# A change to a kernel

A Trainium2 kernel in raw Bass. Each change is traced through the code before it is run; then its result is given, and at the end why.

## The inputs

From the reference program:

~~~python
D_MODEL = 1024
BATCH = 1
SEQ = 512
DEPTH = 2
N_MIXERS = 2
HEAD_DIM = 64
N_Q_HEADS = D_MODEL // HEAD_DIM
N_KV_HEADS = N_Q_HEADS // 4
GROUP = N_Q_HEADS // N_KV_HEADS
ROT_DIM = HEAD_DIM // 4
ROPE_THETA = 500000.0
WINDOW = 128
BLOCK = 128
IDX_HEADS = 8
IDX_DIM = 64
IDX_ROT_DIM = IDX_DIM // 4
TOPK_MAX = 256
D_FF = 4 * D_MODEL
EPS = 1e-6
N_A = (DEPTH + 1) // 2
N_B = DEPTH // 2
QD = N_Q_HEADS * HEAD_DIM
KVD = N_KV_HEADS * HEAD_DIM
A_IN = QD + 2 * KVD
B_SPLITS = [QD, QD + KVD, QD + 2 * KVD, QD + 2 * KVD + IDX_HEADS * IDX_DIM,
            QD + 2 * KVD + IDX_HEADS * IDX_DIM + IDX_DIM]
B_IN = B_SPLITS[-1] + IDX_HEADS
kernel_name = "hybrid_swa_sink_dsa_trunk"
_drawn_inputs = setup_inputs
def setup_inputs(seed: int = 0) -> dict:
    key = jax.random.key(seed)
    ks = jax.random.split(key, 10)
    f32 = jnp.float32
    x = jax.random.normal(ks[0], (BATCH, SEQ, D_MODEL), f32)
    positions = jnp.broadcast_to(jnp.arange(SEQ, dtype=jnp.int32)[None, :], (BATCH, SEQ))
    norm_gains = 1.0 + 0.05 * jax.random.normal(ks[1], (DEPTH, 4, D_MODEL), f32)
    w_mlp_up = jax.random.normal(ks[2], (DEPTH, D_MODEL, D_FF), f32) * D_MODEL ** -0.5
    w_mlp_down = jax.random.normal(ks[3], (DEPTH, D_FF, D_MODEL), f32) * D_FF ** -0.5
    a_w_in = jax.random.normal(ks[4], (N_A, D_MODEL, A_IN), f32) * D_MODEL ** -0.5
    a_w_out = jax.random.normal(ks[5], (N_A, QD, D_MODEL), f32) * QD ** -0.5
    a_sinks = 0.5 * jax.random.normal(ks[6], (N_A, N_Q_HEADS), f32)
    b_w_in = jax.random.normal(ks[7], (N_B, D_MODEL, B_IN), f32) * D_MODEL ** -0.5
    b_w_out = jax.random.normal(ks[8], (N_B, QD, D_MODEL), f32) * QD ** -0.5
    return {"x": x, "positions": positions, "norm_gains": norm_gains,
            "w_mlp_up": w_mlp_up, "w_mlp_down": w_mlp_down,
            "a_w_in": a_w_in, "a_w_out": a_w_out, "a_sinks": a_sinks,
            "b_w_in": b_w_in, "b_w_out": b_w_out}
def setup_inputs(seed=0):
    import zlib
    import numpy as np
    out = dict(_drawn_inputs(seed))
    spreads = {}
    factors = {'a_sinks': 2.935}
    for name, (base, spread) in spreads.items():
        noise = np.random.default_rng([zlib.crc32(name.encode()), seed]).standard_normal(out[name].shape)
        drawn = base * np.exp(spread * noise) if base else spread * noise
        out[name] = __import__('jax').numpy.asarray(drawn.astype(out[name].dtype))
    for name, factor in factors.items():
        out[name] = (out[name] * factor).astype(out[name].dtype)
    return out
~~~

## The kernel

This version passes the check below. Parts that the changes do not touch are left out, as marked.

~~~python
import concourse.bass as bass
from concourse import mybir
from contextlib import ExitStack
P = 128
D, SEQ, DEPTH = 1024, 512, 2
NH, NKV, HD = 16, 4, 64
GROUP = NH // NKV
FF = 4 * D
IDX_HEADS, IDX_DIM = 8, 64
TOPK = min(256, SEQ // 4)
EPS = 1e-6
KT = D // P
# ... lines 13 to 19 left out
UNIT = 4 * 512
# ... lines 21 to 24 left out
IDX_COLS = 88
# ... lines 26 to 41 left out
AT = counts()
# ... lines 43 to 45 left out
STEPS = [(layer, i, g) for layer in range(2) for i in range(NB) for g in range(NKV)]
# ... lines 47 to 64 left out
def hybrid_trunk(nc, x, positions, gains, w_up, w_down, a_in, a_out, sinks, b_in, b_out, consts, out):
# ... lines 66 to 68 left out
    with ctx:
        def sb(name, shape, dt=f32):
            return ctx.enter_context(nc.sbuf_tensor(name, shape, dt))
        def sem(name):
            return ctx.enter_context(nc.semaphore(name))
        xT = sb("xT", [P, KT, SEQ])
        in_hi, in_lo = sb("in_hi", [P, KT, SEQ], f32r), sb("in_lo", [P, KT, SEQ], f32r)
# ... lines 76 to 90 left out
        ones = sb("ones", [P, P])
# ... lines 92 to 94 left out
        banks = [ctx.enter_context(nc.psum_tensor(f"bank{i}", [P, 512], f32)) for i in range(8)]
        ident, rot_t, inv_freq = const[:, 0:P], const[:, P:2 * P], const[:, 2 * P:2 * P + 1]
# ... lines 97 to 124 left out
        half_used = sem("half_used")
        tile_done, tile_out = sem("tile_done"), sem("tile_out")
        gains_t, gains_out = sem("gains_t"), sem("gains_out")
        x_t, x_ready = sem("x_t"), sem("x_ready")
        in_hi_done, in_lo_done = sem("in_hi_done"), sem("in_lo_done")
        sq_done, sq_added, sq_zero = sem("sq_done"), sem("sq_added"), sem("sq_zero")
        ssq_done, ms_done, rstd_done = sem("ssq_done"), sem("ms_done"), sem("rstd_done")
        diag_done, rb_done, rb_out = sem("diag_done"), sem("rb_done"), sem("rb_out")
# ... lines 133 to 154 left out
        NORM = {"in0": 0, "post0": 1, "mlp0": 2, "mlp_post0": 3, "qi": 4, "post1": 5, "mlp1": 6, "mlp_post1": 7}
# ... lines 156 to 163 left out
        def o_place(t, N):
            _, i, g = STEPS[N]
# ... lines 166 to 175 left out
        def _(sp):
            def load(u, src, it=0, d_it=0):
                slot = u % 2
                dst = w_raw[:, slot, :].rearrange("p (k n) -> p k n", k=4)
                if u >= 2:
                    sp.wait_ge(w_lo_done, it * d_it + (u - 1))
                for a in range(2):
                    sp.dma_start(dst[64 * a:64 * a + 64], src(a)).then_inc(w_in[slot], 16)
# ... lines 184 to 186 left out
            for j in range(NB):
                sp.dma_start(x_rows[:, j, :], x[j * P:(j + 1) * P, :]).then_inc(x_in, 16)
            def load_out(name, w):
                u0 = AT[name][0]
# ... lines 191 to 196 left out
            def load_mlp(layer):
                u0 = AT[f"mlp{layer}"][0]
                def quarter(q, it):
                    for j in range(MLP_UNITS):
                        g, h = (j % 4) // 2, j % 2
                        if j < 4:
                            rows, cols = slice(512 * h, 512 * h + 512), bass.ds(q * 1024 + 512 * g, 512)
                            w = w_up[layer]
                        else:
                            rows, cols = bass.ds(q * 1024 + 512 * h, 512), slice(512 * g, 512 * g + 512)
                            w = w_down[layer]
                        v = w[rows, cols].rearrange("(k p) n -> p k n", p=P)
                        load(u0 + j, lambda a: v[64 * a:64 * a + 64], it, MLP_UNITS)
# ... lines 210 to 221 left out
            sp.wait_ge(w_lo_done, u - 1)
            sp.dma_start(dst[:, :, 0:IDX_DIM], b_in[:, c0:c0 + IDX_DIM].rearrange("(k p) n -> p k n", p=P)).then_inc(w_in[u % 2], 16)
# ... lines 224 to 230 left out
            for half in range(2):
                for j in range(NB):
                    sp.wait_ge(out_v, half * NB + j + 1)
                    sp.dma_start(out[j * P:(j + 1) * P, half * 512:half * 512 + 512],
                                 out_rows[:, j, half * 512:half * 512 + 512]).then_inc(out_in, 16)
            sp.wait_ge(out_in, 16 * 2 * NB)
        @block.gpsimd
        def _(pool):
            nc.gpsimd.memset(band[:], 0.0).then_inc(setup_g, 1)
            nc.gpsimd.memset(ones[:], 1.0).then_inc(setup_g, 1)
# ... lines 241 to 245 left out
            def norm_sums(n):
                if n:
                    pool.wait_ge(ssq_done, n)
                if n == NORM["post1"]:
# ... lines 250 to 259 left out
            def rope_first(name, m):
                R = ROPE_AT[name] + m
                rows = IDX_COLS if name == "ki" else P
# ... lines 263 to 274 left out
            for layer in range(DEPTH):
                norm_sums(NORM[("in0", "qi")[layer]])
                pool.wait_ge(cs_done, 2 * layer + 2)
                if layer:
                    for m in range(4):
                        rope_first("qi", m)
                    for m in range(4):
                        rope_add("qi", m)
# ... lines 283 to 294 left out
                norm_sums(NORM[f"post{layer}"])
                norm_sums(NORM[f"mlp{layer}"])
                pool.wait_ge(upd, (2 * layer + 1) * KT)
                nc.gpsimd.memset(y, 0.0).then_inc(y_zero, 1)
                norm_sums(NORM[f"mlp_post{layer}"])
        @block.scalar
        def _(act):
# ... lines 302 to 308 left out
            def split(u, done, heads=False, cols=UNIT, it=0, d_it=0):
                slot = u % 2
                act.wait_ge(w_in[slot], it * (16 * d_it) + 32 * (u // 2 + 1))
                unit_free(u, done)
                if heads:
                    s = w_raw[:, slot, :].rearrange("p (k a r c) -> p k a r c", k=4, a=2, r=4)
                    d = w_hi[:, slot, :].rearrange("p (k r a c) -> p k r a c", k=4, a=2, r=4)
                    for a in range(2):
                        last = nc.scalar.activation(d[:, :, :, a, :], s[:, :, a, :, :], ACT.Copy)
                else:
                    last = nc.scalar.activation(w_hi[:, slot, 0:cols], w_raw[:, slot, 0:cols], ACT.Copy)
                last.then_inc(w_hi_done, 1)
            def feed(n, pre, layer, which, k):
                act.wait_ge(x_ready, n * KT + k + 1)
                nc.scalar.activation(in_hi[:, k, :], xT[:, k, :], ACT.Copy, scale=gain(layer, which, k)).then_inc(in_hi_done, 1)
            def square(norm, src, k):
                if k >= 2:
                    act.wait_ge(sq_added, norm * (KT - 1) + k - 1)
                elif norm:
                    act.wait_ge(ssq_done, norm)
                nc.scalar.activation(sq[:, k % 2, :], src, ACT.Square).then_inc(sq_done, 1)
            def rb_copy(pre, norm):
                act.wait_ge(rb_done, norm + 1)
                nc.scalar.activation(rb[:], banks[rb_bank(norm)][:], ACT.Copy).then_inc(rb_out, 1)
            def copy_raw(name, m):
# ... lines 334 to 337 left out
                rows = IDX_COLS if name == "ki" else P
                nc.scalar.activation(raw[0:rows, R % 4, :], banks[T % 8][0:rows, :], ACT.Copy).then_inc(raw_out, 1)
# ... lines 340 to 344 left out
            def hi_v(name, m):
                V = V_AT[name] + m
                act.wait_ge(vt_done, V + 1)
                bank = banks[(AT[name][1] + 10 + m) % 8]
                nc.scalar.activation(v_place(v_hi, m), bank[:].rearrange("p (j a c) -> p j a c", j=NB, a=2),
# ... lines 350 to 366 left out
            def pt_high(K):
# ... lines 368 to 370 left out
                nc.scalar.activation(pt_hi[:, K % PT_PLACES, :], banks[att_bank(K >= PT_AT[16], 4 + K % 2)][:], ACT.Copy).then_inc(pt_hi_done, 1)
            def o_high(N):
                act.wait_ge(pv_done, PT_AT[N + 1])
                nc.scalar.activation(o_place(in_hi, N), banks[att_bank(N >= 16, 6 + (N // 2) % 2)][:].rearrange("p (r n) -> p r n", r=GROUP),
                                     ACT.Copy).then_inc(o_hi_done, 1)
            def attention(layer):
                base = 16 * layer
                for j in range(19):
# ... lines 379 to 388 left out
                    for c in range(2):
                        for K in blocks_of(base, j - 1, c, c + 1):
                            pt_high(K)
                        if j < 16:
# ... lines 393 to 399 stand in the diff
                        for f in fs:
# ... lines 401 to 408 stand in the diff
                        sp(j)
                    if not (last and layer):
# ... lines 411 to 417 stand in the diff
                for k in range(KT):
                    act.wait_ge(tile_out, t0 + MLP_TILES * (QUARTERS - 1) + 8 + k + 1)
                    square(NORM[f"mlp_post{layer}"], y[:, k, :], k)
            def feed_all(name, n, layer, which):
# ... lines 422 to 431 stand in the diff
            nc.scalar.activation(cos_arg, ang, ACT.Abs).then_inc(trig, 1)
            act.wait_ge(trig, 2)
            nc.scalar.activation(cos[:], cos_arg, ACT.Sin, bias=half_pi, scale=-1.0).then_inc(trig, 1)
            for layer in range(DEPTH):
# ... lines 436 to 441 stand in the diff
                    uk, tk, _ = AT["ki"]
                    split(uq + 1, (tile_done, tq))
                    feed_all("qi", 2, 1, 0)
                    act.wait_ge(setup_v, SETUP_OPS + 1)
                    split(uk, (half_used, gq + 1), cols=KT * IDX_COLS)
                    rb_copy(2, NORM["qi"])
                    for m in range(4):
                        copy_raw("qi", m)
                    split(u0, (tile_done, tq + 4), heads=True)
                    split(u0 + 1, (tile_done, tk + 1), heads=True)
                    for m in range(4):
                        hi_rope("qi", m)
                    copy_raw("ki", 0)
                    hi_rope("ki", 0)
                    act.wait_ge(rope_hi, ROPE_AT["ki"] + 1)
                    act.wait_ge(rope_lo, ROPE_AT["ki"] + 1)
# ... lines 458 to 464 stand in the diff
                        hi_rope(name, m)
                    for m in (range(4 * g, 4 * g + 4) if g < 2 else (9,)):
                        copy_raw(name, m)
                    if g == 1 or not layer and g == 0:
                        split(u0 + 2 * g + 3, (tile_done, t0 + 4 * g + 4), heads=g < 1)
                    if layer and g == 0:
                        for X in range(8 * (NB - 1)):
                            if X == 8:
                                split(u0 + 3, (tile_done, t0 + 4), heads=True)
# ... lines 474 to 477 left out
                            nc.scalar.activation(relu[:, X % 2, 0:W], banks[idx_bank(X)][:, 0:W], ACT.Relu).then_inc(idx_relu, 1)
# ... lines 479 to 483 left out
                split(u0 + 7, (tile_done, t0 + 12))
                u0, t0, g0 = AT[f"out{layer}"]
                for g in range(OUT_GROUPS):
                    split(u0 + 2 * g + 2, (half_used, g0 + g + 1))
                    for k in range(4 * g, 4 * g + 4):
                        act.wait_ge(tile_out, t0 + k + 1)
# ... lines 490 to 496 stand in the diff
            def split(u, done, heads=False, cols=UNIT, it=0, d_it=0):
                slot = u % 2
                dve.wait_ge(w_hi_done, it * d_it + (u + 1))
                if heads:
                    s = w_raw[:, slot, :].rearrange("p (k a r c) -> p k a r c", k=4, a=2, r=4)
                    h = w_hi[:, slot, :].bitcast(f32).rearrange("p (k r a c) -> p k r a c", k=4, a=2, r=4)
                    d = w_lo[:, slot, :].rearrange("p (k r a c) -> p k r a c", k=4, a=2, r=4)
                    for a in range(2):
                        last = nc.vector.tensor_tensor(d[:, :, :, a, :], s[:, :, a, :, :], h[:, :, :, a, :], ALU.subtract)
                else:
                    last = nc.vector.tensor_tensor(w_lo[:, slot, 0:cols], w_raw[:, slot, 0:cols],
                                                   w_hi[:, slot, 0:cols].bitcast(f32), ALU.subtract)
                last.then_inc(w_lo_done, 1)
            def feed_lo(n, layer, which, k):
                dve.wait_ge(in_hi_done, n * KT + k + 1)
                nc.vector.scalar_tensor_tensor(out=in_lo[:, k, :], in0=xT[:, k, :], scalar=gain(layer, which, k),
                                               in1=in_hi[:, k, :].bitcast(f32), op0=ALU.mult,
                                               op1=ALU.subtract).then_inc(in_lo_done, 1)
            def stats(norm):
                dve.wait_ge(ssq_done, norm + 1)
                nc.vector.tensor_scalar(ms, banks[ssq_bank(norm)][:, 0:NB], 1.0 / D, EPS, ALU.mult, ALU.add).then_inc(ms_done, 1)
                dve.wait_ge(rstd_done, norm + 1)
                for j in range(NB):
                    nc.vector.tensor_scalar(diag[:, j, :], ident, rstd[:, j:j + 1], None, ALU.mult).then_inc(diag_done, 1)
            def update(norm, n, layer, which, nxt, u=None):
                dve.wait_ge(rb_done, norm + 1)
                for k in range(KT + 1):
                    if k < KT:
                        if k >= 2:
                            dve.wait_ge(x_ready, n * KT + k - 1)
                        nc.vector.scalar_tensor_tensor(out=tmp_a[:, k % 2, :], in0=y[:, k, :], scalar=gain(layer, which, k),
                                                       in1=banks[rb_bank(norm)][:], op0=ALU.mult, op1=ALU.mult).then_inc(upd, 1)
                    if k and nxt:
                        feed_lo(n, *nxt, k - 1)
                    if k == 4 and nxt:
                        split(u, None)
                    if k < KT:
                        dve.wait_ge(upd, (n - 1) * KT + k + 1)
                        nc.vector.tensor_tensor(xT[:, k, :], xT[:, k, :], tmp_a[:, k % 2, :], ALU.add).then_inc(x_ready, 1)
# ... lines 536 to 539 left out
            def rope_turned(name, m):
                T, R = AT[name][1] + m, ROPE_AT[name] + m
                rows = IDX_COLS if name == "ki" else P
# ... lines 543 to 545 left out
                nc.vector.tensor_tensor(turned[0:rows, R % 2, :], banks[T % 8][0:rows, :], sin_r[0:rows], ALU.mult).then_inc(tile_out, 1)
            def rope_add(name, m):
                R = ROPE_AT[name] + m
                rows = IDX_COLS if name == "ki" else P
# ... lines 550 to 558 left out
            def rope_tiles(name, ms, between):
                last = None
                for m in ms:
# ... lines 562 to 564 left out
                    if last is not None:
                        rope_low(name, last)
                    last = m
                rope_low(name, last)
            def masked(N, r):
# ... lines 570 to 582 left out
                nc.vector.tensor_tensor_reduce(out=probs[:, s, r, 0:W], in0=banks[att_bank(layer, r)][:, 0:W], in1=mask, scale=-SCALE,
# ... lines 584 to 606 left out
            def pt_low(K):
                dve.wait_ge(pt_hi_done, K + 1)
                nc.vector.tensor_tensor(pt_lo[:, K % PT_PLACES, :], banks[att_bank(K >= PT_AT[16], 4 + K % 2)][:], pt_hi[:, K % PT_PLACES, :].bitcast(f32),
                                        ALU.subtract).then_inc(pt_lo_done, 1)
            def o_low(N):
                pair = N // 2
                dve.wait_ge(o_hi_done, pair + 1)
                nc.vector.tensor_tensor(o_place(in_lo, N), banks[att_bank(N >= 16, 6 + pair % 2)][:].rearrange("p (r n) -> p r n", r=GROUP),
                                        o_place(in_hi, N).bitcast(f32), ALU.subtract).then_inc(o_lo_done, 1)
# ... lines 616 to 654 left out
            def index_scores(u):
                dve.wait_ge(wi_t, 1)
                nc.vector.tensor_scalar(wi[:], banks[AT["ki"][1] % 8][:, 0:NB * IDX_COLS].rearrange(
                    "p (j c) -> p j c", j=NB)[:, :, WI_AT:WI_AT + IDX_HEADS], IDX_SCALE, None, ALU.mult).then_inc(wi_out, 1)
                dve.wait_ge(wi_out, 1)
                for X in range(8 * (NB - 1)):
# ... lines 661 to 663 left out
                    if X == 8:
                        split(u, None, heads=True)
# ... lines 666 to 676 left out
                    nc.vector.tensor_tensor(v, v, own, ALU.add).then_inc(top_v, 1)
                top_n[0] += NB - 1
                top_wait()
# ... lines 680 to 686 stand in the diff
                        dve.wait_ge(act_hi_done, it * HID + (h0 + f + 1))
                        nc.vector.tensor_tensor(act_lo[:, f, :], tmp_b[:, f % 3, :], act_hi[:, f, :].bitcast(f32),
                                                ALU.subtract).then_inc(act_lo_done, 1)
                    def hidden(f):
                        dve.wait_ge(tile_done, it * MLP_TILES + (t0 + f + 1))
                        nc.vector.tensor_tensor(tmp_a[:, f % 2, :], banks[(t0 + f) % 8][:], rb[:], ALU.mult).then_inc(tile_out, 1)
                        dve.wait_ge(tile_out, it * MLP_TILES + (t0 + f + 1))
                        if not (isinstance(it, int) and it * HID + h0 + f < 3):
                            dve.wait_ge(act_lo_done, it * HID + (h0 + f - 2))
                        nc.vector.scalar_tensor_tensor(out=tmp_b[:, f % 3, :], in0=tmp_a[:, f % 2, :], scalar=0.0,
                                                       in1=tmp_a[:, f % 2, :], op0=ALU.max, op1=ALU.mult).then_inc(relu2, 1)
                    def down(k):
# ... lines 699 to 710 stand in the diff
                        if f % 4:
                            low(f - 1)
                    low(7)
                    sp(5)
                    sp(6)
                    dve.wait_ge(y_zero, layer + 1)
                    dve.wait_ge(tile_out, it * MLP_TILES + (t0 + 8))
                    for k in range(4):
                        down(k)
                    sp(7)
                    if not (last and layer):
                        sp(8)
                    for k in range(4, 8):
# ... lines 724 to 730 stand in the diff
            nc.vector.memset(half_neg, -0.5).then_inc(setup_v, 1)
            nc.vector.memset(small[:, 12:13], PI / 2).then_inc(setup_v, 1)
            nc.vector.memset(ceiling, -NEG).then_inc(setup_v, 1)
# ... lines 734 to 736 left out
            nc.vector.tensor_copy(gT[:], banks[7][:, 0:DEPTH * 4 * KT]).then_inc(gains_out, 1)
            dve.wait_ge(gains_out, 1)
            for k in range(KT + 1):
                if k < KT:
                    dve.wait_ge(x_t, k + 1)
                    nc.vector.tensor_copy(xT[:, k, :], banks[x_bank(k)][:]).then_inc(x_ready, 1)
                if k:
# ... lines 744 to 750 stand in the diff
            dve.wait_ge(small_in, 32)
            n = [0]
            def link(ins):
# ... lines 754 to 758 left out
            link(nc.vector.tensor_scalar(ang, ang, inv_freq, None, ALU.mult))
            link(nc.vector.tensor_scalar(turns, ang, 1.0 / (2 * PI), ROUND, ALU.mult, ALU.add))
            link(nc.vector.tensor_scalar(turns, turns, -ROUND, None, ALU.add))
# ... lines 762 to 772 stand in the diff
                else:
# ... lines 774 to 781 stand in the diff
                    split(u0 + 1, None, heads=True)
                    rope_tiles("qi", range(4), None)
                    rope_turned("ki", 0)
# ... lines 785 to 792 stand in the diff
                else:
                    split(u0 + 3, None, heads=True)
                split(u0 + 4, None)
                rope_tiles(name, range(4), between)
                split(u0 + 5, None)
                if layer:
                    for _ in range(5):
                        top_round((1, 2))
                split(u0 + 6, None)
                rope_tiles(name, range(4, 8), between)
                def scaled_v(m):
                    R = ROPE_AT[name] + 10 + m
                    dve.wait_ge(tile_done, t0 + 10 + m + 1)
                    dve.wait_ge(rope_lo, R - 4 + 1)
                    nc.vector.tensor_tensor(roped[:, R % 4, :], banks[(t0 + 10 + m) % 8][:], rb[:], ALU.mult).then_inc(v_scaled, 1)
# ... lines 808 to 815 left out
                for m in range(2):
                    dve.wait_ge(v_hi_done, V_AT[name] + m + 1)
                    nc.vector.tensor_tensor(v_place(v_lo, m), banks[(t0 + 10 + m) % 8][:].rearrange(
# ... lines 819 to 829 left out
                split(u0 + 7, None)
                u0, t0, g0 = AT[f"out{layer}"]
                for g in range(OUT_GROUPS):
                    split(u0 + 2 * g + 2, None)
                    for k in range(4 * g, 4 * g + 4):
                        dve.wait_ge(tile_done, t0 + k + 1)
                        nc.vector.tensor_copy(y[:, k, :], banks[(t0 + k) % 8][:]).then_inc(tile_out, 1)
                    if g == 0:
                        split(u0 + 3, None)
# ... lines 839 to 846 stand in the diff
                update(NORM[f"mlp_post{layer}"], 2 * layer + 2, layer, 3, (1, 0) if layer == 0 else None,
                       AT["qi"][0] + 1)
            for half in range(2):
                for j in range(NB):
                    dve.wait_ge(out_t, half * NB + j + 1)
                    nc.vector.tensor_copy(out_rows[:, j, half * 512:half * 512 + 512], banks[(AT["end"][1] + half * 4 + j) % 8][:]).then_inc(out_v, 1)
        @block.tensor
        def _(pe):
            def three(bank, whi, wlo, xhi, xlo, start, stop):
                nc.tensor.matmul(bank, whi, xhi, start=start, stop=False)
                nc.tensor.matmul(bank, wlo, xhi, start=False, stop=False)
                return nc.tensor.matmul(bank, whi, xlo, start=False, stop=stop)
            def unit(u, t0, h, xs, k_ready, it=0, d_u=0, d_t=0, fresh=False, before={}, after={}):
                slot = u % 2
# ... lines 861 to 867 stand in the diff
                    if k not in seen:
                        k_ready(kk)
                        seen.add(k)
                    if k == 0 and m in before:
                        before[m]()
                    if h == 0 and k == 0 and t0 + m >= 8:
                        pe.wait_ge(tile_out, it * d_t + (t0 + m - 7))
                    ins = three(banks[(t0 + m) % 8][:], hi[:, k, m * P:(m + 1) * P], lo[:, k, m * P:(m + 1) * P],
                                xs[0][:, kk, :], xs[1][:, kk, :], h == 0 and k == 0, h == 1 and k == 3)
                    if h == 0 and n == 15:
                        ins.then_inc(half_used, 1)
                    if h == 1 and k == 3:
                        ins.then_inc(tile_done, 1)
                    if k == 3 and m in after:
                        after[m]()
            def ssq(norm):
                pe.wait_ge(sq_added, (norm + 1) * (KT - 1))
                pe.wait_ge(sq_done, (norm + 1) * KT)
                for j in range(NB):
                    col = banks[ssq_bank(norm)][:, j:j + 1]
                    nc.tensor.matmul(col, sq_sum[:, j * P:(j + 1) * P], ones[:, 0:1], start=True, stop=False)
                    ins = nc.tensor.matmul(col, sq[:, (KT - 1) % 2, j * P:(j + 1) * P], ones[:, 0:1], start=False, stop=True)
                ins.then_inc(ssq_done, 1)
            def spread(norm):
                for j in range(NB):
# ... lines 893 to 900 stand in the diff
                pe.wait_ge(raw_out, R + 1)
                nc.tensor.matmul(banks[T % 8][0:rows, :], rot_t[0:rows, 0:rows], raw[0:rows, R % 4, :], start=True, stop=True).then_inc(rot_done, 1)
            def scores(N):
# ... lines 904 to 910 left out
                for r in range(GROUP):
# ... lines 912 to 914 left out
                    ins = three(banks[att_bank(layer, r)][:, 0:W], act_hi[rows, t, qs], act_lo[rows, t, qs],
                                k_hi[rows, p, k0:k0 + W], k_lo[rows, p, k0:k0 + W], True, True)
                    ins.then_inc(s_ready, 1)
            def transposes(N, K):
# ... lines 919 to 928 left out
                for r in range(GROUP):
                    ins = nc.tensor.transpose(banks[att_bank(layer, 4 + K % 2)][:, r * P:(r + 1) * P], probs[:, N % 3, r, c * P:(c + 1) * P], ident)
                ins.then_inc(pt_ready, 1)
            def weighted(N, K):
# ... lines 933 to 937 left out
                first, last = g % 2 == 0 and kb == kbs[0], g % 2 == 1 and kb == kbs[-1]
                if N == 16 * layer:
                    pe.wait_ge(tile_out, AT[f"in{layer}"][1] + 12)
                if first and pair >= 2:
                    pe.wait_ge(o_lo_done, pair - 1)
                c = 2 * HD * g + (HD if g % 2 == 0 else 0)
                three(banks[att_bank(layer, 6 + pair % 2)][:], v_hi[:, kb, c:c + P], v_lo[:, kb, c:c + P],
                      pt_hi[:, K % PT_PLACES, :], pt_lo[:, K % PT_PLACES, :], first, last).then_inc(pv_done, 1)
# ... lines 946 to 958 left out
            def mlp(layer):
                u0, t0, g0 = AT[f"mlp{layer}"]
                h0 = layer * QUARTERS * HID
                n = 2 * layer + 1
                def quarter(it, first):
                    for g in range(2):
# ... lines 965 to 976 stand in the diff
                                 lambda k: pe.wait_ge(act_lo_done, it * HID + (h0 + k + 1)), it, MLP_UNITS, MLP_TILES)
# ... lines 978 to 985 stand in the diff
            pe.wait_ge(gains_out, 1)
            for k in range(KT):
                if k >= 4:
                    pe.wait_ge(x_ready, k - 3)
                for j in range(NB):
                    ins = nc.tensor.transpose(banks[x_bank(k)][:, j * P:(j + 1) * P], x_rows[:, j, k * P:(k + 1) * P], ident)
                ins.then_inc(x_t, 1)
            pe.wait_ge(setup_g, 4)
            for layer in range(DEPTH):
                name = f"in{layer}"
                u0, t0, g0 = AT[name]
                n = 2 * layer
                fed = lambda k: pe.wait_ge(in_lo_done, n * KT + k + 1)
                if layer:
# ... lines 1000 to 1006 stand in the diff
                    lo = w_lo[:, uk % 2, 0:KT * IDX_COLS].rearrange("p (k n) -> p k n", k=KT)
# ... lines 1008 to 1019 stand in the diff
                        for m in range(4 * g - 4, 4 * g):
# ... lines 1021 to 1030 stand in the diff
                        for j in range(NB):
                            ins = nc.tensor.transpose(banks[tk % 8][:, j * IDX_COLS:(j + 1) * IDX_COLS],
                                                      roped[0:IDX_COLS, R % 4, j * P:(j + 1) * P], ident[0:IDX_COLS, 0:IDX_COLS])
# ... lines 1034 to 1037 left out
                        for X in range(8 * (NB - 1)):
                            b, hd = X // 8 + 1, X % 8
                            rows = slice(64 * (hd % 2), 64 * (hd % 2) + 64)
                            if X < 4:
                                pe.wait_ge(tile_out, AT["qi"][1] + 5)
# ... lines 1043 to 1045 left out
                            three(banks[idx_bank(X)][:, 0:W], act_hi[rows, hd // 2, qs], act_lo[rows, hd // 2, qs],
                                  pt_hi[rows, 0, 0:W], pt_lo[rows, 0, 0:W], True, True).then_inc(idx_ready, 1)
                        pe.wait_ge(idx_relu, 8 * (NB - 1))
                for m in range(2):
                    R = ROPE_AT[name] + 10 + m
                    pe.wait_ge(v_scaled, V_AT[name] + m + 1)
                    for j in range(NB):
                        ins = nc.tensor.transpose(banks[(t0 + 10 + m) % 8][:, j * P:(j + 1) * P], roped[:, R % 4, j * P:(j + 1) * P], ident)
                    ins.then_inc(vt_done, 1)
                attention(layer)
                u0, t0, g0 = AT[f"out{layer}"]
                pe.wait_ge(o_lo_done, 8 * (layer + 1))
# ... lines 1058 to 1065 stand in the diff
                if k == 0:
                    pe.wait_ge(tile_out, AT["end"][1])
                if k == 4:
                    pe.wait_ge(x_ready, 5 * KT)
                for j in range(NB):
                    ins = nc.tensor.transpose(banks[(AT["end"][1] + (k // 4) * 4 + j) % 8][:, (k % 4) * P:(k % 4 + 1) * P], xT[:, k, j * P:(j + 1) * P], ident)
# ... lines 1072 to 1105 left out
~~~

## The check

Each version is built for the chip and then run in the instruction-level simulator with its race detector on. The run must end, and the outputs must be finite and agree with the reference within bounds. A version can fail by a data race, a semaphore race, a deadlock, NaN or inf, wrong values, a read of memory that it has not written, or a refusal by the build. The simulator fills memory that was never written with NaN and refuses most reads of bytes that still belong to an earlier tile.

## Change 1, to the kernel above

~~~diff
--- before.py
+++ after.py
@@ -393,7 +393,7 @@
                             expo(N, 2 + c)
             def mlp(layer):
                 u0, t0, g0 = AT[f"mlp{layer}"]
-                def quarter(it, last):
+                def quarter(it, last, first=False):
                     def sp(j):
                         split(u0 + j, mlp_used(it, j - 2, t0, g0), it=it, d_it=MLP_UNITS)
                     def hid(fs):
@@ -401,8 +401,11 @@
                             act.wait_ge(relu2, it * HID + (layer * QUARTERS * HID + f + 1))
                             nc.scalar.activation(act_hi[:, f, :], tmp_b[:, f % 3, :], ACT.Copy).then_inc(act_hi_done, 1)
                     sp(2)
-                    hid(range(0, 4))
+                    if first:
+                        rb_copy(2 * layer + 1, NORM[f"mlp{layer}"])
+                    hid(range(0, 2))
                     sp(3)
+                    hid(range(2, 4))
                     sp(4)
                     hid(range(4, 8))
                     for j in (5, 6, 7):
@@ -411,7 +414,7 @@
                         sp(8)
                     if not last:
                         sp(9)
-                quarter(0, False)
+                quarter(0, False, first=True)
                 with act.Fori(1, QUARTERS - 1) as it:
                     quarter(it, False)
                 quarter(QUARTERS - 1, True)
@@ -422,10 +425,14 @@
                 for k in range(KT):
                     feed(n, PRE[name], layer, which, k)
                     square(NORM[name], xT[:, k, :], k)
-            split(0, None, heads=True)
-            split(1, None, heads=True)
             act.wait_ge(gains_out, 1)
-            feed_all("in0", 0, 0, 0)
+            for k in range(KT):
+                feed(0, 0, 0, 0, k)
+                if k == 1:
+                    split(0, None, heads=True)
+                if k == 5:
+                    split(1, None, heads=True)
+                square(NORM["in0"], xT[:, k, :], k)
             act.wait_ge(setup_v, 2)
             act.wait_ge(trig_v, TRIG_OPS)
             nc.scalar.activation(sin[:], ang, ACT.Sin).then_inc(trig, 1)
@@ -436,6 +443,7 @@
                 name = f"in{layer}"
                 u0, t0, g0 = AT[name]
                 if layer == 0:
+                    split(u0 + 2, (half_used, g0 + 1), heads=True)
                     rb_copy(0, NORM["in0"])
                 else:
                     uq, tq, gq = AT["qi"]
@@ -458,7 +466,8 @@
                     act.dma_start(pt_hi[64:128, 0, :].bitcast(f32), pt_hi[0:64, 0, :].bitcast(f32)).then_inc(ki_dup, 16)
                     act.dma_start(pt_lo[64:128, 0, :].bitcast(f32), pt_lo[0:64, 0, :].bitcast(f32)).then_inc(ki_dup, 16)
                 for g in range(A_IN_GROUPS):
-                    split(u0 + 2 * g + 2, (half_used, g0 + g + 1), heads=g < 1)
+                    if g or layer:
+                        split(u0 + 2 * g + 2, (half_used, g0 + g + 1), heads=g < 1)
                     for m in range(4 * g - 4, 4 * g) if g else ():
                         if m == 7:
                             copy_raw(name, 8)
@@ -490,7 +499,6 @@
                         square(NORM[f"post{layer}"], y[:, k, :], k)
                     split(u0 + 2 * g + 3, (tile_done, t0 + 4 * g + 4))
                 feed_all(f"mlp{layer}", 2 * layer + 1, layer, 2)
-                rb_copy(2 * layer + 1, NORM[f"mlp{layer}"])
                 mlp(layer)
         @block.vector
         def _(dve):
@@ -680,7 +688,7 @@
             def mlp(layer):
                 u0, t0, g0 = AT[f"mlp{layer}"]
                 h0 = layer * QUARTERS * HID
-                def quarter(it, last):
+                def quarter(it, last, first=False):
                     def sp(j):
                         split(u0 + j, None, it=it, d_it=MLP_UNITS)
                     def low(f):
@@ -699,12 +707,16 @@
                         dve.wait_ge(tile_done, it * MLP_TILES + (t0 + 8 + k + 1))
                         nc.vector.tensor_tensor(y[:, k, :], y[:, k, :], banks[(t0 + k) % 8][:], ALU.add).then_inc(tile_out, 1)
                     sp(2)
+                    if first:
+                        stats(NORM[f"mlp{layer}"])
+                        dve.wait_ge(rb_out, 2 * layer + 2)
                     for f in range(4):
+                        if f == 3:
+                            sp(3)
                         hidden(f)
                         if f % 4:
                             low(f - 1)
                     low(3)
-                    sp(3)
                     sp(4)
                     for f in range(4, 8):
                         hidden(f)
@@ -724,7 +736,7 @@
                         down(k)
                     if not last:
                         sp(9)
-                quarter(0, False)
+                quarter(0, False, first=True)
                 with dve.Fori(1, QUARTERS - 1) as it:
                     quarter(it, False)
                 quarter(QUARTERS - 1, True)
@@ -744,7 +756,7 @@
                     if k == 1:
                         dve.wait_ge(x_ready, 1)
                     feed_lo(0, 0, 0, k - 1)
-                if k == 4:
+                if k == 3:
                     split(0, None, heads=True)
             split(1, None, heads=True)
             dve.wait_ge(const_in, 32)
@@ -762,11 +774,12 @@
             for c in TWO_PI_PARTS:
                 link(nc.vector.scalar_tensor_tensor(out=ang, in0=turns, scalar=-c, in1=ang, op0=ALU.mult, op1=ALU.add))
             link(nc.vector.tensor_scalar(ang, ang, PI_IN, -PI_IN, ALU.min, ALU.max))
-            stats(NORM["in0"])
             for layer in range(DEPTH):
                 name = f"in{layer}"
                 u0, t0, g0 = AT[name]
                 if layer == 0:
+                    split(u0 + 2, None, heads=True)
+                    stats(NORM["in0"])
                     dve.wait_ge(trig, 3)
                     dve.wait_ge(rb_out, 1)
                     scaled_tables(0)
@@ -774,8 +787,8 @@
                     uk = AT["ki"][0]
                     gap = w_raw[:, uk % 2, 0:KT * IDX_COLS].rearrange("p (k n) -> p k n", k=KT)[:, :, IDX_DIM:WI_AT]
                     nc.vector.memset(gap, 0.0).then_inc(setup_v, 1)
+                    split(uk, None, cols=KT * IDX_COLS)
                     stats(NORM["qi"])
-                    split(uk, None, cols=KT * IDX_COLS)
                     dve.wait_ge(rb_out, 3)
                     scaled_tables(1)
                     split(u0, None, heads=True)
@@ -785,8 +798,8 @@
                     rope_add("ki", 0)
                     rope_low("ki", 0)
                 between = (lambda: top_round((1, 2))) if layer else None
-                split(u0 + 2, None, heads=True)
                 if layer:
+                    split(u0 + 2, None, heads=True)
                     index_scores(u0 + 3)
                     for _ in range(4):
                         top_round((1, 2, 3))
@@ -839,8 +852,6 @@
                 dve.wait_ge(tile_out, t0 + 8)
                 stats(NORM[f"post{layer}"])
                 update(NORM[f"post{layer}"], 2 * layer + 1, layer, 1, (layer, 2), u0 + 5)
-                stats(NORM[f"mlp{layer}"])
-                dve.wait_ge(rb_out, 2 * layer + 2)
                 mlp(layer)
                 dve.wait_ge(tile_out, AT[f"mlp{layer}"][1] + 64)
                 stats(NORM[f"mlp_post{layer}"])
@@ -861,7 +872,9 @@
                 hi = w_hi[:, slot, :].rearrange("p (k n) -> p k n", k=4)
                 lo = w_lo[:, slot, :].rearrange("p (k n) -> p k n", k=4)
                 pe.wait_ge(w_lo_done, it * d_u + (u + 1))
-                order = [(k, m) for k in range(4) for m in range(4)] if fresh else [(k, m) for m in range(4) for k in range(4)]
+                first_ks = 0 if not fresh else 4 if h == 0 else 2
+                order = [(k, m) for k in range(first_ks) for m in range(4)]
+                order += [(k, m) for m in range(4) for k in range(first_ks, 4)]
                 seen = set()
                 for n, (k, m) in enumerate(order):
                     kk = 4 * h + k
@@ -893,8 +906,17 @@
                     pe.wait_ge(diag_done, NB * norm + j + 1)
                     ins = nc.tensor.matmul(banks[rb_bank(norm)][:, j * P:(j + 1) * P], ones[:], diag[:, j, :], start=True, stop=True)
                 ins.then_inc(rb_done, 1)
+            def stay_warm(bank, n):
+                for _ in range(n):
+                    nc.tensor.matmul(bank[:, 0:P], ones[:], ident, start=True, stop=True)
+            def post_norm(norm, bank):
+                stay_warm(bank, 8)
+                ssq(norm)
+                stay_warm(bank, 9)
+                spread(norm)
+                stay_warm(bank, 14)
             def norm_steps(norm):
-                return {0: lambda: ssq(norm), 2: lambda: spread(norm)}
+                return {1: lambda: ssq(norm)}, {0: lambda: spread(norm)}
             def rotate(name, m):
                 T, R = AT[name][1] + m, ROPE_AT[name] + m
                 rows = IDX_COLS if name == "ki" else P
@@ -965,12 +987,13 @@
                         for h in range(2):
                             before, after = {}, {}
                             if first and (g, h) == (0, 1):
-                                after = norm_steps(NORM[f"mlp{layer}"])
+                                after = norm_steps(NORM[f"mlp{layer}"])[0]
                             if first and (g, h) == (1, 0):
+                                after = norm_steps(NORM[f"mlp{layer}"])[1]
                                 before = {2: lambda: pe.wait_ge(rb_out, n + 1)}
                             unit(u0 + 2 * g + h, t0 + 4 * g, h, (in_hi, in_lo),
                                  lambda k: pe.wait_ge(in_lo_done, n * KT + k + 1), it, MLP_UNITS, MLP_TILES,
-                                 fresh=first and (g, h) == (0, 0), before=before, after=after)
+                                 fresh=first and g == 0, before=before, after=after)
                     for g in range(2):
                         for h in range(2):
                             unit(u0 + 4 + 2 * g + h, t0 + 8 + 4 * g, h, (act_hi, act_lo),
@@ -978,8 +1001,7 @@
                 quarter(0, True)
                 with pe.Fori(1, QUARTERS) as it:
                     quarter(it, False)
-                ssq(NORM[f"mlp_post{layer}"])
-                spread(NORM[f"mlp_post{layer}"])
+                post_norm(NORM[f"mlp_post{layer}"], banks[t0 % 8][:])
             pe.wait_ge(const_in, 32)
             nc.tensor.transpose(banks[7][:, 0:DEPTH * 4 * KT], g_rows[:], ident[0:DEPTH * 4 * KT, 0:DEPTH * 4 * KT]).then_inc(gains_t, 1)
             pe.wait_ge(x_in, 16 * NB)
@@ -1000,7 +1022,7 @@
                     uq, tq, _ = AT["qi"]
                     uk, tk, _ = AT["ki"]
                     unit(uq, tq, 0, (in_hi, in_lo), fed, fresh=True)
-                    unit(uq + 1, tq, 1, (in_hi, in_lo), fed, after=norm_steps(NORM["qi"]))
+                    unit(uq + 1, tq, 1, (in_hi, in_lo), fed, fresh=True, after=norm_steps(NORM["qi"])[0])
                     pe.wait_ge(w_lo_done, uk + 1)
                     pe.wait_ge(tile_out, tk - 7)
                     hi = w_hi[:, uk % 2, 0:KT * IDX_COLS].rearrange("p (k n) -> p k n", k=KT)
@@ -1008,12 +1030,14 @@
                     for k in range(KT):
                         ins = three(banks[tk % 8][0:IDX_COLS, :], hi[:, k, :], lo[:, k, :], in_hi[:, k, :], in_lo[:, k, :], k == 0, k == KT - 1)
                     ins.then_inc(tile_done, 1)
+                    spread(NORM["qi"])
                     for m in range(4):
                         rotate("qi", m)
                 for g in range(A_IN_GROUPS):
                     rb_read = {m: lambda: pe.wait_ge(rb_out, n + 1)
                                for m in ((1,) if layer and g == 0 else (2,) if not layer and g == 1 else ())}
-                    unit(u0 + 2 * g, t0 + 4 * g, 0, (in_hi, in_lo), fed, fresh=not layer and g == 0, before=rb_read)
+                    spread_in0 = norm_steps(NORM["in0"])[1] if not layer and g == 1 else {}
+                    unit(u0 + 2 * g, t0 + 4 * g, 0, (in_hi, in_lo), fed, fresh=not layer and g == 0, before=rb_read, after=spread_in0)
                     if g == 0 and layer:
                         rotate("ki", 0)
                     elif g:
@@ -1021,10 +1045,10 @@
                             rotate(name, m)
                     after = {}
                     if g == 0 and layer == 0:
-                        after = norm_steps(NORM["in0"])
+                        after = norm_steps(NORM["in0"])[0]
                     elif g == 2:
                         after = {2: lambda: rotate(name, 8), 3: lambda: rotate(name, 9)}
-                    unit(u0 + 2 * g + 1, t0 + 4 * g, 1, (in_hi, in_lo), fed, after=after)
+                    unit(u0 + 2 * g + 1, t0 + 4 * g, 1, (in_hi, in_lo), fed, fresh=not layer and g == 0, after=after)
                     if g == 0 and layer:
                         R = ROPE_AT["ki"]
                         pe.wait_ge(rope_done, R + 1)
@@ -1058,8 +1082,7 @@
                 for g in range(OUT_GROUPS):
                     for h in range(2):
                         unit(u0 + 2 * g + h, t0 + 4 * g, h, (in_hi, in_lo), lambda k: None)
-                ssq(NORM[f"post{layer}"])
-                spread(NORM[f"post{layer}"])
+                post_norm(NORM[f"post{layer}"], banks[t0 % 8][:])
                 mlp(layer)
             for k in range(KT):
                 pe.wait_ge(x_ready, 4 * KT + k + 1)
~~~

### Trace

1. The hunks, in order.
 - ACT `mlp`: `first` moves `rb_copy` behind `sp(2)`. `hid(range(0, 4))` is cut in two around `sp(3)`.
 - ACT start: splits 0 and 1 move inside the feed loop (`w_hi`, `in_hi`, `sq`).
 - ACT layer 0: `split(u0 + 2)` moves ahead of `rb_copy(0, ...)`, and the `g` loop skips it.
 - ACT: the old `rb_copy` before `mlp(layer)` goes.
 - DVE `mlp`: `stats` and the `rb_out` wait follow `sp(2)`, and `sp(3)` moves before `hidden(3)`.
 - DVE start: `split(0)` at k 3. Layer 0: `split(u0 + 2)` before `stats`. Layer 1: `split(uk)` before `stats`.
 - PE `unit`: new `order` under `fresh`. `norm_steps` now returns two dictionaries.
 - PE: `stay_warm` and `post_norm` write `banks[t0 % 8]`, reading `ones` and `ident`.
 - PE: `spread` moves to the next unit (in0, mlp) or behind the ki tile (qi).

2. ACT and DVE start. Could the interleave stall? ACT issues feed 0, square 0, feed 1, split 0, and feed 1 needs `x_ready` 2. DVE at k=3 has already issued copies 0 to 3 and `feed_lo` 0 to 2, which need `in_hi_done` 3. ACT reaches feed 2 after split 0, which needs only its load. ACT's square 2 needs `sq_added` 1, from Pool adding square 0. DVE's split 0 needs `w_hi_done` 1. ACT's feed 5 needs `x_ready` 6, which DVE writes after split 0, and no wait of that split points at feed 5. PE's transpose 4 needs `x_ready` 1. `act.wait_ge(gains_out, 1)` still precedes every `gain`. There is no cycle.

3. Layer 0, split 2. ACT waits `half_used` 1, which unit 0 gives at n=15. Unit 0 needs `w_lo_done` 1 and `in_lo_done` 8, both issued by DVE earlier. DVE then does split 2 (`w_lo_done` 3) and `stats`. PE runs unit 1 with `ssq` after m=1, then unit 2, with `spread` after m=0 and `before[2]` waiting `rb_out` 1. `rb_copy` on ACT comes after split 2 and waits `rb_done` 1. The chain is ssq, stats, spread, rb_copy, m=2. Layer 0 has `split(u0 + 3)` next in both engines' printed order, so unit numbers stay consecutive.

4. The new `order`. With `fresh` and h=0, `first_ks` is 4: k outermost, as before, and n=15 is (3,3). With h=1 it is 2: (0,0..3), (1,0..3), then (2,0),(3,0),(2,1),(3,1) and so on. Each tile still ends at k=3, in m order, and (3,3) is last, so `tile_done` t0+4 still means that the whole unit was read. The flags depend on (h, k), not n: `start` at h=0,k=0 and `stop` at h=1,k=3. Four open groups lie in four banks, so no `first_mm` clears another group's bits; the Trainium skill's PSUM page confines that clearing to one bank.

5. MLP, first quarter. ACT: `sp(2)`, `rb_copy`, hid 0 and 1, `sp(3)`, hid 2 and 3. DVE: `sp(2)`, `stats`, `rb_out` 2, hidden 0, hidden 1, low 0, hidden 2, low 1, `sp(3)`, hidden 3, low 2. Does low 1 starve? It needs `act_hi_done` h0+2, which hid(0..1) supplies before ACT's `sp(3)`. DVE's `sp(3)` needs that ACT split, with `relu2` 2 already given. Hid 2 needs `relu2` 3, from hidden 2, which precedes `sp(3)`. Hidden 3 needs `act_lo_done` h0+1, from low 0. Up to its m=0, PE's unit u0+2 waits newly only for `sp(2)`, so `spread` after that m=0 is reachable. A middle trip differs only by `it` multiples; the last by omitting `sp(8)` on layer 1 and `sp(9)`. `mlp_used` is not printed, but its arguments are unchanged.

6. Readers of `rb`. `hidden` reads SBUF `rb`, and DVE waits `rb_out` 2*layer+2 before the first. ACT's overwrite waits `rb_done`, which needs diagonals that DVE wrote after its earlier reads of `rb`. `rb_out` counts stay 1, 2, 3, 4 in the order in0, mlp0, qi, mlp1.

7. Layer 1, qi. PE: unit uq, unit uq+1 with `ssq`, the ki tile, `spread`, rotations. The ki tile needs `w_lo_done` uk+1; DVE now gives it before `stats`. ACT's `split(uk)` needs `half_used` gq+1, after unit uq. `rb_copy(2, ...)` then waits for `spread`, which depends on nothing later in ACT.

8. `stay_warm` in `post_norm`, the added write. Is bank t0 % 8 still being read by DVE? For out, unit u0+2 waits at most `tile_out` t0, which does not cover tile t0. However unit u0+3 waits `w_lo_done` u0+4. DVE's text runs split(u0+2), copies t0 to t0+3, then `split(u0 + 3, None)`, so that increment follows the copy of tile t0. The skill's PSUM page gives VectorE a strict FIFO, and its VectorE page puts a flush after each operation; the increment belongs to a later instruction there. The wait precedes the warm matmuls on PE.

9. The same for mlp_post. Bank t0 % 8 last held down tile 0 of the last quarter. PE's unit u0+7 waits DVE's `sp(7)`, and DVE issues `down(0)` to `down(3)` before `sp(7)`. The read is ordered again.

10. Could bank t0 % 8 be the rb bank that `update` reads during the last 14 warm matmuls? `rb_bank` is left out, but after post the kernel starts mlp tiles at that same bank (out has 8 tiles) as soon as feed 0 lands, while `update` still reads rb. Those writes have no other wait on `update`, so the passing kernel needs a different bank. After mlp_post0, qi begins 64 tiles on, at the same bank, likewise; after mlp_post1 the end transposes start there after `x_ready` 4*KT+1.

11. `ssq_bank` is also left out. It matters for the 9 warm matmuls and for tile t0+4 or ki written before `spread`, which now precede a certain read by `stats`. The printed lines neither show nor refute an overlap.

12. Operands: `bank[:, 0:P]` is 128 fp32 columns, one bank, from fp32 `ones` and `ident`, both written (`setup_g` 4, `const_in` 32). Later groups in that bank begin with `start=True` on PE, so the warm values vanish.

13. Weighing: no cycle, miscounted semaphore or unordered read is found. The riskiest access is the first warm write to `banks[t0 % 8]`, closed by `w_lo_done` from the split that follows DVE's read. The residue is the unseen `ssq_bank`. The forecast is that the version passes.

Verdict before the run: it passes the check (chance of passing: 77 in 100).

### Result

The version passed the check.

## Why change 1 passed

A near version failed with a data race:

~~~text
RaceCondition: Single-core race (core 0)
WRITE(in_hi) without proper synchronization with prior op READ(in_hi) which is PE instruction #974, but this WRITE is only synchronized with PE instructions through #960.
Prior Instruction I-5659 :  PE Matmult out=[dt.float32@bank4_set:[[512, 128], [1, 512]]] in=[dt.float32r@in_hi_set:[[4096, 128], [1, 512]], dt.float32r@in_hi_set:[[4096, 128], [1, 128]]] start_tensor_calc=True stop_tensor_calc=True tile_size=(128, 128) tile_position=(0, 0) 
[cut]
~~~

From that version to this one (the hunks that bear on the fault; 7 others are left out):

~~~diff
--- before.py
+++ after.py
@@ -907,5 +909,5 @@
             def stay_warm(bank, n):
                 for _ in range(n):
-                    nc.tensor.matmul(bank, in_hi[:, 0, 0:P], in_hi[:, 0, :], start=True, stop=True)
+                    nc.tensor.matmul(bank[:, 0:P], ones[:], ident, start=True, stop=True)
             def post_norm(norm, bank):
                 stay_warm(bank, 8)
~~~

The weakest place is `post_norm`. It ends with `stay_warm(bank, 14)`, issued after `spread`, whose last matmul gives `rb_done`. Everything downstream waits on that increment: `update` begins with `dve.wait_ge(rb_done, norm + 1)`, its adds give `x_ready`, and `feed` on ACT waits only for `x_ready` before it overwrites `in_hi`. Nothing in that chain covers the 14 matmuls that follow.

In the near version those matmuls read `in_hi[:, 0, 0:P]` and `in_hi[:, 0, :]`. The message shows this: the unprotected read is PE instruction #974, the write is synchronized only through #960, and the gap is 14. The output is 512 columns of bank4, with both inputs in `in_hi`. #960 is then likely the last `spread` matmul, and the write is likely the next `feed`; the message is cut before naming it.

The passing version has `nc.tensor.matmul(bank[:, 0:P], ones[:], ident, start=True, stop=True)`. No printed line writes `ones` or `const` after the set-up that PE awaits with `setup_g` 4 and `const_in` 32, so a late warm matmul has no later writer to collide with. The rule comes from the code and the message: a wait on a matmul's increment covers PE's matmuls up to the incrementing one, not what is issued behind it. The output bank is guarded separately by `w_lo_done`, from a DVE split issued after the bank's reader.

On a chip. No chip run of this version is shown, and a pass in the simulator leaves that open.

The trace in hindsight. Steps 8 and 9 decided the forecast: they order the first warm write after DVE's last read of `banks[t0 % 8]`. The pass agrees with them. Step 12 checks that `ones` and `ident` are written before use, but never asks who writes the operands after the 14 late matmuls, which is the very thing that failed in the near version; step 13 accordingly names only the bank write as the riskiest access.

Two details of the trace are false, though neither changes the forecast. Step 3 says that unit 0 needs `in_lo_done` 8: with h=0 it reads only k 0 to 3, so it waits for `in_lo_done` 4, and unit 1 is the one that waits for 8. Step 5 says that a middle trip differs only by `it` multiples: it also runs with `first` false, so it leaves out `stats`, the `rb_out` waits, `rb_copy`, `ssq`, `spread` and the `fresh` order. Step 5 also leaned on the unprinted body of `mlp_used`, step 10 inferred `rb_bank` from the passing kernel, and step 11 left `ssq_bank` open. The pass settles, for the simulator only, that these raise no detected conflict.

To carry over. When filler matmuls are added behind the instruction that gives the semaphore, check each operand's next writer as well as the output bank. A wait on that semaphore does not cover the filler's reads, so they need operands that nothing rewrites or a later increment.
